# Entry stage of layer 0: a separate landing buffer for the second input-weight block, with the load, split and token-turn order rearranged around it

A Trainium2 kernel in raw Bass, reviewed for correctness before it was run.

## The reference

~~~python
import math
import jax, jax.numpy as jnp
from jax import lax
import numpy as np
D_MODEL = 1024
BATCH = 1
SEQ = 512
DEPTH = 2
N_BRANCH = 4
BRANCH_WIDTH = D_MODEL // 2
POOL_WINDOWS = (2, 4, 8, 16)
POOL_GROUPS = len(POOL_WINDOWS)
POOL_GROUP_DIM = BRANCH_WIDTH // POOL_GROUPS
HGRN_HEAD_DIM = 128
HGRN_HEADS = BRANCH_WIDTH // HGRN_HEAD_DIM
HGRN_CHUNK = 64
GMLP_CHUNK = 128
GMLP_GROUPS = 4
GMLP_GROUP_DIM = BRANCH_WIDTH // GMLP_GROUPS
FOX_HEAD_DIM = 128
FOX_HEADS = BRANCH_WIDTH // FOX_HEAD_DIM
FOX_BLOCK = 128
N_IN = BRANCH_WIDTH * (1 + 4 + 2 + 3) + FOX_HEADS
PEER_HEADS = 8
PEER_N_KEYS = 128
PEER_N_EXPERTS = PEER_N_KEYS * PEER_N_KEYS
PEER_TOPK = 16
PEER_QUERY_DIM = 256
PEER_HALF = PEER_QUERY_DIM // 2
PEER_BLOCK = 128
ALPHA = (2.0 * DEPTH) ** 0.25
BETA = (8.0 * DEPTH) ** -0.25
LN_EPS = 1e-5
RMS_EPS = 1e-6
NEG_BIG = -1e30
kernel_name = "hybrid_pool_hgrn2_gmlp_fox_peer_deepnorm"
def layer_norm(x, g, b):
    xf = x.astype(jnp.float32)
    mu = jnp.mean(xf, -1, keepdims=True)
    var = jnp.mean(jnp.square(xf - mu), -1, keepdims=True)
    return ((xf - mu) * lax.rsqrt(var + LN_EPS) * g + b).astype(x.dtype)
def rms_norm(x, g):
    xf = x.astype(jnp.float32)
    return xf * lax.rsqrt(jnp.mean(jnp.square(xf), -1, keepdims=True) + RMS_EPS) * g
def pool_mixer(p, pool_w, pool_scale):
    B, S, _ = p.shape
    pf = p.astype(jnp.float32)
    cs = jnp.cumsum(pf, axis=1)
    cs = jnp.concatenate([jnp.zeros_like(cs[:, :1]), cs], axis=1)
    t1 = jnp.arange(1, S + 1, dtype=jnp.float32)[None, :, None]
    outs = []
    for g, w in enumerate(POOL_WINDOWS):
        sl = slice(g * POOL_GROUP_DIM, (g + 1) * POOL_GROUP_DIM)
        cg = cs[..., sl]
        lo = jnp.pad(cg[:, :S + 1 - w], ((0, 0), (w - 1, 0), (0, 0)))
        mean = (cg[:, 1:] - lo) / jnp.minimum(t1, float(w))
        outs.append(mean - pf[..., sl])
    d = jnp.stack(outs, axis=2).astype(p.dtype)
    y = jnp.einsum('bsgc,gcd->bsgd', d, pool_w).reshape(B, S, BRANCH_WIDTH)
    return y * pool_scale
def hgrn2_mixer(q, f_raw, i, g, lb, norm_g):
    B, S, _ = q.shape
    H, Dh, C = HGRN_HEADS, HGRN_HEAD_DIM, HGRN_CHUNK
    n = S // C
    zf = f_raw.astype(jnp.float32)
    k = (1.0 - lb) * jax.nn.sigmoid(-zf)
    log_f = jnp.log1p(-k)
    def chunks(z):
        return z.astype(jnp.float32).reshape(B, n, C, H, Dh).transpose(1, 0, 3, 2, 4)
    mask = jnp.tril(jnp.ones((C, C), bool))[None, None, :, :, None]
    def step(state, inp):
        qc, kc, vc, lc = inp
        b = jnp.cumsum(lc, axis=2)
        o_inter = jnp.einsum('bhtk,bhkv->bhtv', qc * jnp.exp(b), state)
        diff = b[:, :, :, None, :] - b[:, :, None, :, :]
        decay = jnp.exp(jnp.where(mask, diff, NEG_BIG))
        a = jnp.einsum('bhtk,bhtsk,bhsk->bhts', qc, decay, kc)
        o = o_inter + jnp.einsum('bhts,bhsv->bhtv', a, vc)
        b_last = b[:, :, -1:, :]
        new_state = jnp.exp(b_last[:, :, 0, :, None]) * state + jnp.einsum(
            'bhsk,bhsv->bhkv', kc * jnp.exp(b_last - b), vc)
        return new_state, o
    s0 = jnp.zeros((B, H, Dh, Dh), jnp.float32)
    _, o = lax.scan(step, s0, (chunks(jax.nn.silu(q.astype(jnp.float32))), chunks(k), chunks(i), chunks(log_f)))
    o = o.transpose(1, 0, 3, 2, 4).reshape(B, S, H, Dh)
    o = rms_norm(o, norm_g).reshape(B, S, BRANCH_WIDTH)
    return (o * jax.nn.silu(g.astype(jnp.float32))).astype(q.dtype)
def gmlp_mixer(u, v, ln_g, ln_b, ws, bs):
    B, S, _ = u.shape
    n = S // GMLP_CHUNK
    u = jax.nn.gelu(u)
    v = layer_norm(jax.nn.gelu(v), ln_g, ln_b)
    vc = v.reshape(B, n, GMLP_CHUNK, GMLP_GROUPS, GMLP_GROUP_DIM)
    ws_causal = ws * jnp.tril(jnp.ones((GMLP_CHUNK, GMLP_CHUNK), ws.dtype))
    s = jnp.einsum('gts,bnsgc->bntgc', ws_causal, vc) + bs.T[None, None, :, :, None]
    return u * s.reshape(B, S, BRANCH_WIDTH)
def fox_mixer(q, k, v, f_logit):
    B, S, _ = q.shape
    H, Dh, Bq = FOX_HEADS, FOX_HEAD_DIM, FOX_BLOCK
    nb = S // Bq
    c = jnp.cumsum(jax.nn.log_sigmoid(f_logit.astype(jnp.float32)), axis=1).transpose(0, 2, 1)
    qh = q.reshape(B, S, H, Dh).transpose(0, 2, 1, 3) * (Dh ** -0.5)
    kh = k.reshape(B, S, H, Dh).transpose(0, 2, 1, 3)
    vh = v.reshape(B, S, H, Dh).transpose(0, 2, 1, 3)
    qb = qh.reshape(B, H, nb, Bq, Dh).transpose(2, 0, 1, 3, 4)
    cb = c.reshape(B, H, nb, Bq).transpose(2, 0, 1, 3)
    pos_k = jnp.arange(S)
    def block(args):
        qi, ci, blk = args
        pos_q = blk * Bq + jnp.arange(Bq)
        logits = jnp.einsum('bhtd,bhsd->bhts', qi.astype(jnp.float32), kh.astype(jnp.float32))
        logits = logits + ci[..., None] - c[:, :, None, :]
        logits = jnp.where(pos_q[:, None] >= pos_k[None, :], logits, NEG_BIG)
        p = jax.nn.softmax(logits, axis=-1)
        return jnp.einsum('bhts,bhsd->bhtd', p.astype(vh.dtype), vh)
    o = lax.map(block, (qb, cb, jnp.arange(nb)))
    return o.transpose(1, 0, 3, 2, 4).reshape(B, S, BRANCH_WIDTH)
def token_mixer_block(x, w_in, b_fox_f, pool_w, pool_scale, lb, hgrn_norm_g,
                      gmlp_ln_g, gmlp_ln_b, gmlp_ws, gmlp_bs, w_gate, b_gate, w_branch, w_out):
    B, S, D = x.shape
    W = BRANCH_WIDTH
    h = jnp.einsum('bsd,dn->bsn', x, w_in)
    splits = [W * j for j in range(1, 11)]
    (p_in, hq, hf, hi, hg, gu, gv, fq, fk, fv, ff) = jnp.split(h, splits, axis=-1)
    a = pool_mixer(p_in, pool_w, pool_scale)
    b = hgrn2_mixer(hq, hf, hi, hg, lb, hgrn_norm_g)
    c = gmlp_mixer(gu, gv, gmlp_ln_g, gmlp_ln_b, gmlp_ws, gmlp_bs)
    d = fox_mixer(fq, fk, fv, ff + b_fox_f)
    br = jnp.stack([a, b, c, d], axis=2)
    gates = jax.nn.sigmoid(jnp.einsum('bsd,dn->bsn', x, w_gate) + b_gate).reshape(B, S, N_BRANCH, D)
    merged = jnp.einsum('bsmw,mwd,bsmd->bsd', br, w_branch, gates)
    return jnp.einsum('bsd,de->bse', merged, w_out)
def peer_ffn(x, wq, keys, u_tab, v_tab):
    B, S, D = x.shape
    T = B * S
    xt = x.reshape(T, D)
    q = jnp.einsum('td,dn->tn', xt, wq).reshape(T, PEER_HEADS, 2, PEER_HALF).astype(jnp.float32)
    s1 = jnp.einsum('thd,hkd->thk', q[:, :, 0], keys[0].astype(jnp.float32))
    s2 = jnp.einsum('thd,hkd->thk', q[:, :, 1], keys[1].astype(jnp.float32))
    v1, i1 = lax.top_k(s1, PEER_TOPK)
    v2, i2 = lax.top_k(s2, PEER_TOPK)
    cand = (v1[..., :, None] + v2[..., None, :]).reshape(T, PEER_HEADS, PEER_TOPK * PEER_TOPK)
    cidx = (i1[..., :, None] * PEER_N_KEYS + i2[..., None, :]).reshape(T, PEER_HEADS, PEER_TOPK * PEER_TOPK)
    top_s, pos = lax.top_k(cand, PEER_TOPK)
    eidx = jnp.take_along_axis(cidx, pos, axis=-1)
    gate = jax.nn.softmax(top_s, axis=-1).astype(x.dtype)
    nblk = T // PEER_BLOCK
    def blk(args):
        xb, eb, gb = args
        hidden = jax.nn.gelu(jnp.einsum('td,thkd->thk', xb, u_tab[eb]))
        return jnp.einsum('thk,thkd->td', gb * hidden, v_tab[eb])
    y = lax.map(blk, (xt.reshape(nblk, PEER_BLOCK, D),
                      eidx.reshape(nblk, PEER_BLOCK, PEER_HEADS, PEER_TOPK),
                      gate.reshape(nblk, PEER_BLOCK, PEER_HEADS, PEER_TOPK)))
    return y.reshape(B, S, D)
def setup_inputs(seed: int = 0) -> dict:
    key = jax.random.key(seed)
    ks = jax.random.split(key, 24)
    f32 = jnp.float32
    L, D, W = DEPTH, D_MODEL, BRANCH_WIDTH
    def nrm(k, shape, scale):
        return jax.random.normal(k, shape, f32) * scale
    return {
        "x": nrm(ks[0], (BATCH, SEQ, D), 1.0),
        "w_in": nrm(ks[1], (L, D, N_IN), D ** -0.5),
        "b_fox_f": nrm(ks[2], (L, FOX_HEADS), 0.1),
        "pool_w": nrm(ks[3], (L, POOL_GROUPS, POOL_GROUP_DIM, POOL_GROUP_DIM), POOL_GROUP_DIM ** -0.5),
        "pool_scale": 1.0 + nrm(ks[4], (L, W), 0.02),
        "hgrn_lb_logits": nrm(ks[5], (L, W), 0.1),
        "hgrn_norm_g": 1.0 + nrm(ks[6], (L, HGRN_HEAD_DIM), 0.02),
        "gmlp_ln_g": 1.0 + nrm(ks[7], (L, W), 0.02),
        "gmlp_ln_b": nrm(ks[8], (L, W), 0.02),
        "gmlp_ws": nrm(ks[9], (L, GMLP_GROUPS, GMLP_CHUNK, GMLP_CHUNK), 0.02),
        "gmlp_bs": 1.0 + nrm(ks[10], (L, GMLP_GROUPS, GMLP_CHUNK), 0.01),
        "w_gate": nrm(ks[11], (L, D, N_BRANCH * D), D ** -0.5),
        "b_gate": nrm(ks[12], (L, N_BRANCH * D), 0.02),
        "w_branch": nrm(ks[13], (L, N_BRANCH, W, D), BETA * W ** -0.5),
        "w_out": nrm(ks[14], (L, D, D), BETA * D ** -0.5),
        "ln1_g": 1.0 + nrm(ks[15], (L, D), 0.02),
        "ln1_b": nrm(ks[16], (L, D), 0.02),
        "peer_wq": nrm(ks[17], (L, D, PEER_HEADS * PEER_QUERY_DIM), D ** -0.5),
        "peer_keys": nrm(ks[18], (L, 2, PEER_HEADS, PEER_N_KEYS, PEER_HALF), PEER_HALF ** -0.5),
        "peer_u": nrm(ks[19], (L, PEER_N_EXPERTS, D), D ** -0.5),
        "peer_v": nrm(ks[20], (L, PEER_N_EXPERTS, D), BETA),
        "ln2_g": 1.0 + nrm(ks[21], (L, D), 0.02),
        "ln2_b": nrm(ks[22], (L, D), 0.02),
    }
def reference(x, w_in, b_fox_f, pool_w, pool_scale, hgrn_lb_logits, hgrn_norm_g, gmlp_ln_g, gmlp_ln_b,
              gmlp_ws, gmlp_bs, w_gate, b_gate, w_branch, w_out, ln1_g, ln1_b, peer_wq, peer_keys,
              peer_u, peer_v, ln2_g, ln2_b):
    p_lb = jax.nn.softmax(hgrn_lb_logits.astype(jnp.float32), axis=0)
    lower_bounds = jnp.cumsum(p_lb, axis=0) - p_lb[0]
    for l in range(DEPTH):
        mix = token_mixer_block(x, w_in[l], b_fox_f[l], pool_w[l], pool_scale[l], lower_bounds[l],
                                hgrn_norm_g[l], gmlp_ln_g[l], gmlp_ln_b[l], gmlp_ws[l], gmlp_bs[l],
                                w_gate[l], b_gate[l], w_branch[l], w_out[l])
        x = layer_norm(ALPHA * x + mix, ln1_g[l], ln1_b[l])
        ffn = peer_ffn(x, peer_wq[l], peer_keys[l], peer_u[l], peer_v[l])
        x = layer_norm(ALPHA * x + ffn, ln2_g[l], ln2_b[l])
    return x
_drawn_inputs = setup_inputs
def setup_inputs(seed=0):
    import zlib
    import numpy as np
    out = dict(_drawn_inputs(seed))
    spreads = {}
    factors = {'b_fox_f': 3.092,
     'pool_scale': 3.573,
     'hgrn_lb_logits': 8.0,
     'hgrn_norm_g': 4.133,
     'gmlp_ln_g': 29.332,
     'gmlp_ln_b': 29.96,
     'gmlp_bs': 14.59,
     'b_gate': 4.354}
    for name, (base, spread) in spreads.items():
        noise = np.random.default_rng([zlib.crc32(name.encode()), seed]).standard_normal(out[name].shape)
        drawn = base * np.exp(spread * noise) if base else spread * noise
        out[name] = __import__('jax').numpy.asarray(drawn.astype(out[name].dtype))
    for name, factor in factors.items():
        out[name] = (out[name] * factor).astype(out[name].dtype)
    return out
~~~

## The kernel before

This version passed the check below.

Parts that the change does not touch are left out, as marked.

~~~python
import math
from contextlib import ExitStack
import concourse.bass as bass
from concourse import mybir
F32 = mybir.dt.float32
F32R = mybir.dt.float32r
U32 = mybir.dt.uint32
U16 = mybir.dt.uint16
ALU = mybir.AluOpType
ACT = mybir.ActivationFunctionType
AX = mybir.AxisListType.X
ds = bass.ds
P = 128
D_MODEL = 1024
SEQ = 512
DEPTH = 2
KT = D_MODEL // P
NT = SEQ // P
W = D_MODEL // 2
WT = W // P
POOL_WINDOWS = (2, 4, 8, 16)
PEER_HEADS = 8
TOPK = 16
PAIRS = PEER_HEADS * TOPK
N_LISTS = 2 * PEER_HEADS
ALPHA = (2.0 * DEPTH) ** 0.25
LN_EPS = 1e-5
RMS_EPS = 1e-6
NEG_BIG = -1e30
LOWEST = -3.0e38
FOX_SCALE = float(P) ** -0.5
LEVELS = (64, 32, 16, 8)
FORGET_ROWS = (0, 32, 64, 96)
DIAG = 8
EC = 4
NG = P // EC
FAR = P
TD = SEQ - FAR
DT = TD // P
TB = 32
NTB = TD // TB
AHEAD_ROUTE = 12
AHEAD_SPREAD = 3
SPLIT_AHEAD = 2
NG_AHEAD = AHEAD_ROUTE + AHEAD_SPREAD
NG_FULL = NG - NG_AHEAD
GATES_EARLY = 6
GATES_AHEAD = 16
N_EXPERTS = P * P
RING = 5
FAR_DOTS = (13,) * 8 + (12,) * 2
FAR_PER_GROUP = FAR_DOTS + (13,) * 6 + (4,) * 11 + (3,) * 2 + (0,) * 2
WIDE = 4
N_CAND = WIDE * TOPK + (TOPK - WIDE) * WIDE
T_POOL, T_HQ, T_GU, T_FQ, T_HF, T_FK = range(6)
N_HI, N_HG, N_GV, N_FV = range(4)
W_IN_ORDER = (0, 1, 5, 7, 2, 8, 3, 4, 6, 9)
def make_link(eng, sem, start=0):
# ... lines 59 to 64 left out
    return link
def as_f32(v):
    return v.bitcast(F32)
def matmul_split(nc, out, lhsT, rhs, first, last):
# ... lines 69 to 71 left out
    return nc.tensor.matmul(out, ll, rh, start=False, stop=last)
def matmul_high(nc, out, high, rhs, first):
    rh, rl = rhs
    nc.tensor.matmul(out, high, rl, start=first, stop=False)
    nc.tensor.matmul(out, high, rh, start=False, stop=False)
def build_program(nc, a):
    with ExitStack() as whole:
        class Signals:
            def __init__(self):
                self.named, self.held = {}, ExitStack()
            def __call__(self, name):
                if name not in self.named:
                    self.named[name] = self.held.enter_context(nc.semaphore(name))
# ... lines 85 to 92 left out
        def sb(ctx, name, shape, dt=F32, side="left"):
            n = layers_seen[name] = layers_seen.get(name, -1) + 1
            return ctx.enter_context(nc.sbuf_tensor(f"{name}_{n}" if n else name, shape, dt, side=side))
        bank = [whole.enter_context(nc.psum_tensor(f"bank{i}", [P, 512], F32)) for i in range(8)]
# ... lines 97 to 184 left out
        class Norm:
# ... lines 186 to 219 left out
            def turn(self, t):
                for half in range(2):
# ... lines 222 to 225 left out
                    tr.then_inc(self.s["turned"], 1)
            def high(self, act, t):
                for half in range(2):
                    act.wait_ge(self.s["turned"], 2 * t + half + 1)
                    nc.scalar.activation(xh[:, 4 * half:4 * half + 4, t * P:(t + 1) * P],
                                         bank[2 * t + half][:].rearrange("p (q n) -> p q n", q=4), ACT.Copy).then_inc(self.s["high_done"], 1)
            def low(self, dve, t):
                for half in range(2):
                    part = (slice(None), slice(4 * half, 4 * half + 4), slice(t * P, (t + 1) * P))
                    dve.wait_ge(self.s["high_done"], 2 * t + half + 1)
                    nc.vector.tensor_tensor(xl[part], bank[2 * t + half][:].rearrange("p (q n) -> p q n", q=4), as_f32(xh[part]),
                                            ALU.subtract).then_inc(self.s["low_done"], 1)
        def project_sems():
            return dict(loaded=[sem(f"pj_w_loaded{r}") for r in range(2)], w_high=sem("pj_w_high"), w_low=sem("pj_w_low"),
                        mm_done=sem("pj_mm_done"), kept=(sem("pj_kept_a"), sem("pj_kept_v")))
        def enter_stage(layer, projT, projN, w_ff, ffT, peer_before, load_next, first_block):
            n_T, n_N = 3, 2
            n_pairs = n_T + n_N
            with ExitStack() as ctx:
                raw = first_block[0].rearrange("p (r k n) -> p r k n", r=2, n=512)
                wh, wl = ([v.rearrange("p (k n) -> p k n", n=512), sb(ctx, name, [P, KT, 512], F32R)[:]]
                          for name, v in zip(("in_wh", "in_wl"), first_block[1:]))
                lbl, lb_work, lb_exp = (sb(ctx, n, [P, c, WT]) for n, c in (("lb_logits", DEPTH), ("lb_work", 4), ("lb_exp", DEPTH)))
                sh = sb(ctx, "in_sh", [P, KT, WT], F32R)
                sl = sb(ctx, "in_sl", [P, KT, WT], F32R)
                early = projT[:].rearrange("p b q n -> p (b q n)")
                parts = [early[:, D_MODEL * i:D_MODEL * j] for i, j in ((0, 3), (3, 5), (5, 6), (6, 7))]
                norm = Norm(ctx, "in", parts[0].rearrange("p (t d) -> p t d", d=D_MODEL),
                            parts[1].rearrange("p (t d) -> p t d", d=D_MODEL), parts[2], parts[3], rows_at=(1, 64))
                s, pj = norm.s, project_sems()
                loaded, w_high, w_low, mm_done, kept = (pj[n] for n in ("loaded", "w_high", "w_low", "mm_done", "kept"))
                small_in, small_h, small_l = sem("pj_small_in"), sem("pj_small_h"), sem("pj_small_l")
                x_in = [sem(f"ln_in{t}") for t in range(NT)]
                once = {n: sem(f"cn_{n}") for n in ("ident_done", "dve_chain", "pool_chain", "lb_in", "lb_shift", "lb_expd", "rc_seed")}
                def block_of(j, b):
                    return 2 * n_T + b if j == 0 else 2 * n_T + 2 + b
                with nc.Block() as block:
                    @block.sync
                    def _(sp):
                        def load(j, b):
                            for r in range(2):
                                if 2 * j + b:
                                    sp.wait_ge(w_low, 4 * j + 2 * b + r - 1)
                                sp.dma_start(raw[:, r], a["w_in"][layer, block_of(j, b)][:, 4 * r:4 * r + 4, :]).then_inc(loaded[r], 16)
                        def store(t):
                            if layer:
                                sp.wait_ge(s["x_ready"], t + 1)
                                sp.dma_start(a["x_res"][:, t], norm.tokens(t)).then_inc(s["x_out"], 16)
                        if layer:
                            sp.dma_start(norm.g_row, a["ln2_g"][layer - 1].partition_broadcast(P)).then_inc(s["rows_in"], 16)
                            sp.dma_start(norm.b_row, a["ln2_b"][layer - 1].partition_broadcast(P)).then_inc(s["rows_in"], 16)
                            for t in range(1, NT):
                                sp.dma_start(norm.tokens(t), a["x_mid"][:, t - 1]).then_inc(x_in[t], 16)
                        else:
                            for t in range(NT):
                                sp.dma_start(norm.tokens(t), a["x"].rearrange("o (t p) d -> p (o t) d", p=P)[:, t]).then_inc(x_in[t], 16)
                                if t == 0:
                                    load(0, 0)
                            sp.dma_start(lbl[:], a["hgrn_lb_logits"]).then_inc(once["lb_in"], 16)
                            load(0, 1)
                        store(1)
                        sp.dma_start(w_ff[:], a["w_ff"][layer]).then_inc(small_in, 16)
                        for r in range(2):
                            sp.wait_ge(w_low, 3 + r)
                            sp.dma_start(raw[:, r], a["w_in"][layer, 0][:, 4 * r:4 * r + 4, :]).then_inc(loaded[r], 16)
                        store(2)
                        store(3)
                        for r in range(2):
                            sp.wait_ge(w_low, 5 + r)
                            sp.dma_start(raw[:, r], a["w_in"][layer, 1][:, 4 * r:4 * r + 4, :]).then_inc(loaded[r], 16)
                        with sp.Fori(0, n_T - 1) as i:
                            for b in range(2):
                                for r in range(2):
                                    sp.wait_ge(w_low, 4 * i + 2 * b + r + 7)
                                    sp.dma_start(raw[:, r], a["w_in"][layer, 2 * i + b + 2][:, 4 * r:4 * r + 4, :]).then_inc(loaded[r], 16)
                        for b in range(2):
                            load(n_pairs - 1, b)
                        if layer:
                            sp.wait_ge(s["x_out"], 16 * NT)
                        sp.wait_ge(s["turned"], 2)
                        load_next(sp)
                    @block.tensor
                    def _(pe):
                        def turn(t):
                            if layer:
                                pe.wait_ge(s["x_ready"], t + 1)
                            else:
                                if t == 0:
                                    pe.wait_ge(once["ident_done"], 1)
                                pe.wait_ge(x_in[t], 16)
                            norm.turn(t)
                        def first(t, b):
                            tok = slice(t * P, (t + 1) * P)
# ... lines 319 to 362 left out
                    def pairs_after_first(eng, split, copy, scaled, parity):
                        def out(j, b, dst, first, copy=copy):
                            for n in range(4 * b + parity, 4 * b + 4, 2):
                                eng.wait_ge(mm_done, 8 * j + n + 1)
                                copy(dst[:, 2 * (j - first) + n // 4, n % 4, :], bank[n][:]).then_inc(kept[parity], 1)
                        if layer:
                            eng.wait_ge(s["x_out"], 16 * NT)
                        with eng.Fori(1, n_T) as j:
                            out(j, 0, projT, 1)
                            split(j + 1, 0)
                            out(j, 1, projT, 1)
                            split(j + 1, 1)
                        out(n_T, 0, projT, 1)
                        split(n_pairs - 1, 0)
                        out(n_T, 1, projT, 1, scaled)
                        split(n_pairs - 1, 1)
                        for b in range(2):
                            out(n_pairs - 1, b, projN, n_pairs - 2)
                    @block.scalar
                    def _(act):
                        def copy(o, i):
                            return nc.scalar.activation(o, i, ACT.Copy)
                        def scaled(o, i):
                            return nc.scalar.activation(o, i, ACT.Copy, scale=FOX_SCALE)
                        def high(j, b):
                            if isinstance(j, int) and j == 1:
                                act.wait_ge(mm_done, 7 + b)
                            elif not isinstance(j, int) or j:
                                act.wait_ge(mm_done, 8 * j + 4 * b - 4)
                            for r in range(2):
                                act.wait_ge(loaded[r], 32 * j + 16 * b + 16)
                                nc.scalar.activation(wh[b][:, 4 * r:4 * r + 4, :], raw[:, r], ACT.Copy).then_inc(w_high, 1)
                        for t in range(NT):
                            if layer and t:
                                norm.root(act, t)
                            if t < 2 and layer == 0:
                                high(0, t)
                            elif t == 0:
                                high(0, 1)
                            if layer == 0 or t:
                                norm.high(act, t)
                            if t:
                                keep_first(act, copy, 0, t - 1)
                        high(1, 0)
                        keep_first(act, copy, 0, NT - 1)
                        high(1, 1)
                        if layer == 0:
                            constants(nc, None, None, act, once, lbl, lb_work, lb_exp)
                        pairs_after_first(act, high, copy, scaled, 0)
                        act.wait_ge(small_in, 16)
                        nc.scalar.activation(sh[:], w_ff[:], ACT.Copy).then_inc(small_h, 1)
                    @block.vector
                    def _(dve):
                        link = make_link(dve, s["chain"])
                        def copy(o, i):
                            return nc.vector.tensor_copy(o, i)
                        def scaled(o, i):
                            return nc.vector.tensor_scalar(o, i, FOX_SCALE, None, ALU.mult)
                        def low(j, b):
                            for r in range(2):
                                dve.wait_ge(w_high, 4 * j + 2 * b + r + 1)
                                nc.vector.tensor_tensor(wl[b][:, 4 * r:4 * r + 4, :], raw[:, r], as_f32(wh[b][:, 4 * r:4 * r + 4, :]),
                                                        ALU.subtract).then_inc(w_low, 1)
                        for t in range(NT):
                            if layer and t:
                                dve.wait_ge(x_in[t], 16)
                                norm.normalize(dve, link, t, add=True)
                            if t < 2 and layer == 0:
                                low(0, t)
                            elif t == 0:
                                low(0, 1)
                            if layer == 0 or t:
                                norm.low(dve, t)
                            if t:
                                keep_first(dve, copy, 1, t - 1)
                        low(1, 0)
                        keep_first(dve, copy, 1, NT - 1)
                        low(1, 1)
                        if layer == 0:
                            constants(nc, None, dve, None, once, lbl, lb_work, lb_exp)
                        pairs_after_first(dve, low, copy, scaled, 1)
                        dve.wait_ge(small_h, 1)
                        nc.vector.tensor_tensor(sl[:], w_ff[:], as_f32(sh[:]), ALU.subtract).then_inc(small_l, 1)
                        dve.wait_ge(mm_done, 8 * n_pairs + 1)
                        nc.vector.tensor_copy(ffT[:], bank[0][0:WT, :])
                    @block.gpsimd
                    def _(pool):
                        if layer == 0:
                            constants(nc, pool, None, None, once, lbl, lb_work, lb_exp)
                        else:
                            pool.dma_reset()
                            peer_before.clear(pool)
        def query_stage(layer, merged, early, keys, mixed, qT, load_next, raw, wo_in):
            with ExitStack() as ctx:
                wh = sb(ctx, "qs_wh", [P, KT * D_MODEL], F32R)
                wl = sb(ctx, "qs_wl", [P, KT * D_MODEL], F32R)
                wo_raw, wo_h, wo_l = (v[:].rearrange("p (k n) -> p k n", n=D_MODEL) for v in (raw, wh, wl))
                wq_raw = raw[:].rearrange("p (r k n) -> p r k n", r=2, n=512)
                wq_h, wq_l = (v[:].rearrange("p (b k n) -> p b k n", b=2, n=512) for v in (wh, wl))
                mh, ml = mixed[:, 0], mixed[:, 1]
                rows = [keys[:, 8 * i:8 * i + 8, :].rearrange("p l n -> p (l n)") for i in range(2)]
                norm = Norm(ctx, "qs", early[:, 0:DT, :], early[:, DT:DT + 2, :], *rows)
# ... lines 465 to 470 left out
                with nc.Block() as block:
                    @block.sync
                    def _(sp):
                        sp.dma_start(x_far[:], x_dram[:, 0]).then_inc(x_in, 16)
                        for j in range(2, 4):
                            sp.wait_ge(wo_low, 2 * j - 2)
                            sp.dma_start(wo_raw[:, j % 2 * 2:j % 2 * 2 + 2, :], a["w_out"][layer, :, 2 * j:2 * j + 2, :]).then_inc(wo_in[j], 16)
                        sp.dma_start(early[:, 0:DT, :], x_dram[:, 1:]).then_inc(x_in, 16)
                        sp.dma_start(norm.g_row, a["ln1_g"][layer].partition_broadcast(P)).then_inc(s["rows_in"], 16)
                        sp.dma_start(norm.b_row, a["ln1_b"][layer].partition_broadcast(P)).then_inc(s["rows_in"], 16)
                        def load(n):
                            for r in range(2):
                                if n == 0:
                                    sp.wait_ge(wo_low, 6 + 2 * r)
                                else:
                                    sp.wait_ge(w_low, 2 * n + r - 1)
                                sp.dma_start(wq_raw[:, r], a["peer_wq"][layer, n][:, 4 * r:4 * r + 4, :]).then_inc(loaded[r], 16)
                        def store(t):
                            sp.wait_ge(s["x_ready"], t + 1)
# ... lines 490 to 500 left out
                    def _(pe):
                        def first_projection():
                            for k in range(KT):
# ... lines 504 to 506 left out
                                for left, right, low in ((mh, wo_h, None), (ml, wo_h, mixed_low), (mh, wo_l, wo_low)):
                                    if low is not None:
                                        pe.wait_ge(low, k + 1)
                                    for j in range(4):
                                        t, half = j // 2, j % 2
# ... lines 512 to 565 left out
                    def _(act):
                        def copy(o, i):
                            return nc.scalar.activation(o, i, ACT.Copy)
                        def high(i, b):
                            if i:
                                act.wait_ge(mm_done, 4 * b + 4)
# ... lines 572 to 575 left out
                            for r in range(2):
                                act.wait_ge(loaded[r], 32 * i + 16 * b + 16)
                                nc.scalar.activation(wq_h[:, b, 4 * r:4 * r + 4, :], wq_raw[:, r], ACT.Copy).then_inc(w_high, 1)
                        nc.scalar.activation(mh[:, 0, :], merged[:, 0, :], ACT.Copy).then_inc(wo_high, 1)
                        for k in range(1, KT):
                            nc.scalar.activation(mh[:, k, :], merged[:, k, :], ACT.Copy)
                            act.wait_ge(wo_in[k // 2], 16)
                            nc.scalar.activation(wo_h[:, k, :], wo_raw[:, k % 4, :], ACT.Copy).then_inc(wo_high, 1)
                        norm.root(act, 0)
                        norm.root(act, 1)
# ... lines 586 to 599 left out
                    def _(dve):
                        link = make_link(dve, s["chain"])
                        def copy(o, i):
                            return nc.vector.tensor_copy(o, i)
                        def low(i, b, parts=range(2)):
                            for r in parts:
                                dve.wait_ge(w_high, 4 * i + 2 * b + r + 1)
                                nc.vector.tensor_tensor(wq_l[:, b, 4 * r:4 * r + 4, :], wq_raw[:, r], as_f32(wq_h[:, b, 4 * r:4 * r + 4, :]),
                                                        ALU.subtract).then_inc(w_low, 1)
# ... lines 609 to 615 left out
                        for k in range(KT):
                            dve.wait_ge(wo_high, k + 1)
                            nc.vector.tensor_tensor(ml[:, k, :], merged[:, k, :], as_f32(mh[:, k, :]), ALU.subtract).then_inc(mixed_low, 1)
                            if k == 0:
                                dve.wait_ge(wo_first, 1)
# ... lines 621 to 642 left out
        for layer in range(DEPTH):
            with ExitStack() as upper:
# ... lines 645 to 675 left out
                def first_u(stage, group):
                    def load(sp, r):
                        half = slice(EC // 2 * r, EC // 2 * (r + 1))
                        sp.dma_start(ur[:, half], a["peer_u"][layer, group, :, half]).then_inc(peer(f"{stage}_u_in{r}"), 16)
# ... lines 680 to 709 left out
def merge_stage(nc, a, layer, sb, sem, bank, projT, xh, xl, spare, merged, wo_raw, wo_in, clear_entered):
    KW = KT + WT
    with ExitStack() as ctx:
# ... lines 713 to 743 left out
        THIRD_AT = KT + 1
        first_full = projT[:, 4:6].rearrange("p j h t -> p j (h t)")[:, :, 0:KW * P].rearrange("p j (k n) -> p j k n", n=P)
        def raw_of(n, b):
            if isinstance(n, int) and n < 2:
                return spare[:].rearrange("p (b k n) -> p b k n", b=2, n=P)[:, n]
# ... lines 749 to 759 left out
        with nc.Block() as block:
            @block.sync
            def _(sp):
                sp.dma_start(b_gate[:], a["b_gate"][layer]).then_inc(bias_in, 16)
                def load(n, m, dt, b):
                    sp.dma_start(raw[:, b, needed(n)], a["w_merge"][layer, m, dt, :, needed(n)]).then_inc(loaded[b], 16)
                def load_logits(n):
                    sp.dma_start(gate[:, n % 2, :], a["gate_logits"][n]).then_inc(logits_in[n % 2], 16)
# ... lines 768 to 795 left out
            def _(pe):
                pe.sem_inc(br_mm, 2)
                for m in range(4):
                    if m:
                        pe.wait_ge(br_low, branches_rounded(m))
                    def multiply(n, dt, b):
                        if isinstance(n, int) and n == 0:
                            pe.wait_ge(w_high, 1)
                            for k in range(WT):
                                pe.wait_ge(br_high, k + 1)
# ... lines 806 to 813 left out
                        if isinstance(n, int) and n == GATES_AHEAD:
                            pe.wait_ge(w_high, n + 1)
                            pe.wait_ge(gated, n + 1)
                            for k in range(KT):
# ... lines 818 to 837 left out
            def _(act):
                act.sem_inc(gated, 2)
                def split_branch(m, parts=None):
# ... lines 841 to 843 left out
                    for part in parts:
                        nc.scalar.activation(brh[:, m % 2, part], projT[:, m, part], ACT.Copy).then_inc(br_high, 1)
                def high(n, b):
                    act.wait_ge(br_mm, n + 1)
                    if isinstance(n, int) and n in (GATES_AHEAD, GATES_AHEAD + 1):
                        act.wait_ge(full_in[b], 16)
                    else:
                        act.wait_ge(loaded[b], round_of(n, b))
                    nc.scalar.activation(wh[:, b, needed(n)], raw_of(n, b), ACT.Copy).then_inc(w_high, 1)
                high(0, 0)
                split_branch(0)
                high(1, 1)
                act.wait_ge(bias_in, 16)
                for m in range(4):
                    if m in (0, 2):
                        split_branch(m + 1)
                    def sigmoids(n, dt, b, last=False):
# ... lines 861 to 863 left out
                        else:
                            act.wait_ge(gate_mm, n + 1 - GATES_AHEAD)
                            act.wait_ge(prods, n + 1)
                        nc.scalar.activation(gate[:, b, :], gate[:, b, :] if here else bank[b][:], ACT.Sigmoid, bias=b_gate[:, dt, m:m + 1] if isinstance(dt, int) else b_gate[:, ds(dt, 1), m]).then_inc(gated, 1)
                        if not last:
                            high(n + 2, b)
# ... lines 870 to 880 left out
            def _(dve):
                V = nc.vector
# ... lines 883 to 885 left out
                def split_branch(m, k=None):
                    if m == 2:
                        dve.wait_ge(br_high, WT + 2 + k)
                        V.tensor_tensor(brl[:, 0, k], projT[:, 2, k], as_f32(brh[:, 0, k]), ALU.subtract).then_inc(br_low, 1)
                        return
                    if m:
                        dve.wait_ge(br_high, branches_rounded(m))
                        V.tensor_tensor(brl[:, m % 2], projT[:, m], as_f32(brh[:, m % 2]), ALU.subtract).then_inc(br_low, 1)
                        return
                    for k in range(WT):
                        dve.wait_ge(br_high, k + 1)
                        V.tensor_tensor(brl[:, 0, k], projT[:, 0, k], as_f32(brh[:, 0, k]), ALU.subtract).then_inc(br_low, 1)
                def low(n, b):
                    dve.wait_ge(w_high, n + 1)
                    V.tensor_tensor(wl[:, b, needed(n)], raw_of(n, b), as_f32(wh[:, b, needed(n)]),
                                    ALU.subtract).then_inc(w_low, 1)
# ... lines 902 to 930 left out
class HiddenAhead:
# ... lines 932 to 944 left out
    def load(self, sp, n, r):
        H = EC // 2
# ... lines 947 to 949 left out
    def store(self, sp, n, r):
        H = EC // 2
        sp.wait_ge(self.h_act, EC * n + H * r + H + 4)
        sp.dma_start(self.a["hidden"][self.first + n, :, H * r:H * r + H], self.hid[:, H * r:H * r + H]).then_inc(self.h_out[r], 16)
    def load_for_next_stage(self, sp, groups, r):
        H = EC // 2
        sp.wait_ge(self.u_low, EC * groups + H * r + H)
        self.load_next(sp, r)
    def loads_and_stores(self, sp, groups):
# ... lines 959 to 967 left out
        for r in range(2):
            sp.wait_ge(self.h_out[r], 16 * groups + 16)
    def high(self, act, n, c):
        act.wait_ge(self.u_in[c // (EC // 2)], 16 * n + 16)
        act.wait_ge(self.h_mm, EC * n + c + 1)
        self.nc.scalar.activation(self.uh[:, c], self.ur[:, c], ACT.Copy).then_inc(self.u_high, 1)
    def low(self, eng, n, c):
        eng.wait_ge(self.u_high, EC * n + c + 1)
        eng.tensor_tensor(self.ul[:, c], self.ur[:, c], as_f32(self.uh[:, c]), ALU.subtract).then_inc(self.u_low, 1)
    def multiply(self, pe, n, c, part=slice(0, KT)):
        xh, xl = self.x
# ... lines 979 to 986 left out
    def high_for_next(self, act, c):
        act.wait_ge(self.next_in, 16)
        act.wait_ge(self.h_mm, EC * self.groups + c + 1)
        self.nc.scalar.activation(self.uh[:, c], self.ur[:, c], ACT.Copy).then_inc(self.next_high, 1)
    def low_for_next(self, eng, c):
        eng.wait_ge(self.next_high, c + 1)
        eng.tensor_tensor(self.ul[:, c], self.ur[:, c], as_f32(self.uh[:, c]), ALU.subtract).then_inc(self.next_low, 1)
    def multiply_for_next(self, pe, c):
        xh, xl = self.x
# ... lines 996 to 1005 left out
class Far:
# ... lines 1007 to 1034 left out
    def weigh(self, dve):
        V = self.nc.vector
# ... lines 1037 to 1046 left out
def route_stage(nc, a, layer, sb, sem, bank, qT, keys, x, u, load_next, ident, iota_row, rowT, colT, gateT, far):
    H, K = PEER_HEADS, TOPK
    with ExitStack() as ctx:
# ... lines 1050 to 1076 left out
        LEAD = 2
        PER_TILE = EC * AHEAD_ROUTE // NT
        EXP_AT = 3 * PER_TILE // 4
        TURN_AT = PER_TILE // 2
# ... lines 1081 to 1083 left out
        with nc.Block() as block:
# ... lines 1085 to 1135 left out
            def _(act):
                def keep_scores(t):
                    act.wait_ge(sc_free, t + 1)
                    for j in range(4):
                        act.wait_ge(scored, 4 * t + j + 1)
                        nc.scalar.activation(sc[:, 4 * j:4 * j + 4, :].rearrange("p q n -> p (q n)"), bank[j][:],
                                             ACT.Copy).then_inc(sc_ready, 1)
                def gelu_and_next(act, n, c):
                    ahead.gelu(act, n, c)
# ... lines 1145 to 1151 left out
                def keep_pairs(t):
                    act.wait_ge(turned, 3 * t + 3)
                    for j, dst in enumerate((rowT, colT, gateT)):
                        nc.scalar.activation(dst[:, (t - 1) * P:t * P], bank[3][:, j * P:(j + 1) * P], ACT.Copy).then_inc(taken, 1)
                act.sem_inc(sc_ready, 4)
                act.sem_inc(taken, 3)
# ... lines 1158 to 1180 left out
            def _(dve):
                V = nc.vector
# ... lines 1183 to 1266 left out
def spread_stage(nc, a, layer, sb, sem, bank, x, u, load_next, iota_row, rowT, colT, gateT):
    STEP = 16
    with ExitStack() as ctx:
# ... lines 1270 to 1282 left out
        TURNS = TB // STEP
        STEPS = NTB * TURNS
        CHUNKS = EC * AHEAD_SPREAD
# ... lines 1286 to 1294 left out
        with nc.Block() as block:
# ... lines 1296 to 1347 left out
            def _(act):
# ... lines 1349 to 1355 left out
                def body(n):
# ... lines 1357 to 1359 left out
                    for g in range(4):
                        act.wait_ge(spread, 4 * n + g + 5)
                        nc.scalar.activation(stage[:, b, :, q * STEP + 4 * g:q * STEP + 4 * g + 4],
                                             bank[g][:].rearrange("p (t c) -> p c t", t=4), ACT.Copy).then_inc(kept, 1)
                        if g == 1 and n + 1 < STEPS:
                            one_hot_rows(n + 1)
# ... lines 1366 to 1391 left out
def experts_stage(nc, a, layer, sb, sem, bank, xh, xl, u, far, storing, projected, closing_norm, first_block, pj):
    V, A = nc.vector, nc.scalar.activation
    H = EC // 2
    with ExitStack() as ctx:
# ... lines 1396 to 1398 left out
        G = sb(ctx, "G", [P, NTB, EC, TB])
# ... lines 1400 to 1435 left out
        with nc.Block() as block:
            @block.sync
            def _(sp):
# ... lines 1439 to 1476 left out
                def load_w(block, r):
                    sp.dma_start(next_raw[:, r], a["w_in"][layer + 1, block][:, 4 * r:4 * r + 4, :]).then_inc(pj["loaded"][r], 16)
                def load_closing():
                    sp.wait_ge(far_done, 1)
# ... lines 1481 to 1561 left out
            def _(act):
                act.sem_inc(h_act, 4)
                def split_u(n, c):
                    act.wait_ge(u_in[c // H], 16 * n + 16)
                    act.wait_ge(h_mm, EC * n + c + 1)
                    A(uh[:, c], ur[:, c], ACT.Copy).then_inc(u_high, 1)
                def gelu(n, b, c):
                    act.wait_ge(h_mm, EC * n + c + 5)
# ... lines 1570 to 1572 left out
                def split_w(n, b, c):
                    if c == 0:
                        act.wait_ge(y_mm, 2 * n + 2)
                    act.wait_ge(w_mul, EC * n + c + 5)
                    A(wh[:, b, c, :], hid[:, b, c, :], ACT.Copy).then_inc(w_high, 1)
                def split_v(n, r):
                    act.wait_ge(v_in[r], 16 * n + 16)
                    act.wait_ge(y_mm, 2 * n + r + 3)
                    for c in range(0, EC, 2):
                        A(vh[:, c:c + 2, cols(r)], vr[:, c:c + 2, cols(r)], ACT.Copy).then_inc(v_high, 1)
                def first_period(n, before):
                    b = 1 - before
# ... lines 1585 to 1630 left out
                else:
                    norm.high(act, 0)
                    for r in range(2):
                        act.wait_ge(pj["loaded"][r], 16)
                        A(next_high[:, 4 * r:4 * r + 4, :], next_raw[:, r], ACT.Copy).then_inc(pj["w_high"], 1)
            @block.vector
            def _(dve):
# ... lines 1638 to 1642 left out
                def split_u(n, c):
                    dve.wait_ge(u_high, EC * n + c + 1)
                    V.tensor_tensor(ul[:, c], ur[:, c], as_f32(uh[:, c]), ALU.subtract).then_inc(u_low, 1)
                def times_gates(n, c):
                    if c == 0:
# ... lines 1648 to 1654 left out
                def weights_low(n, c):
                    dve.wait_ge(w_high, EC * n + c + 1)
                    V.tensor_tensor(wl[:, n % 2, c, :], hid[:, n % 2, c, :], as_f32(wh[:, n % 2, c, :]), ALU.subtract).then_inc(w_low, 1)
                def split_v(n, r):
                    for c in range(0, EC, 2):
# ... lines 1660 to 1710 left out
                else:
                    norm.low(dve, 0)
                    for r in range(2):
                        dve.wait_ge(pj["w_high"], r + 1)
                        V.tensor_tensor(next_low[:, 4 * r:4 * r + 4, :], next_raw[:, r], as_f32(next_high[:, 4 * r:4 * r + 4, :]),
                                        ALU.subtract).then_inc(pj["w_low"], 1)
def mixer_stage(nc, a, layer, sb, sem, mg_loaded, bank, x, spare, projT, projN, ffT, ident, ident_r, lvl_mask, neg_mask, head_sel,
                pool_rc, scan_keep, one_minus_lb, minus_rest, fmax, fsum):
    V = nc.vector
    NL = len(LEVELS)
    with ExitStack() as ctx:
# ... lines 1722 to 1773 left out
        UNITS = WT * NT
# ... lines 1775 to 1792 left out
        def high_gate(act, n):
            act.wait_ge(gl_in[n % 2], 16 * (n // 2) + 16)
            if n >= 2:
                act.wait_ge(gl_mm, n - 1)
            nc.scalar.activation(gl_wh[:, n % 2], raw_gate(n), ACT.Copy).then_inc(gl_high, 1)
        def low_gate(dve, n):
            dve.wait_ge(gl_high, n + 1)
            nc.vector.tensor_tensor(gl_wl[:, n % 2], raw_gate(n), as_f32(gl_wh[:, n % 2]), ALU.subtract).then_inc(gl_low, 1)
        def bank_of_gate(n):
            return bank[n % 2] if n < GATES_EARLY else bank[3]
# ... lines 1803 to 1825 left out
        def keep_gate(act, n):
            act.wait_ge(gl_mm, n + 1)
            if n >= 2:
                act.wait_ge(gl_out[n % 2], 16 * (n // 2))
            nc.scalar.activation(gl_kept[:, n % 2, :], bank_of_gate(n)[:], ACT.Copy).then_inc(gl_ready, 1)
            if n + 2 < GATES_AHEAD:
                high_gate(act, n + 2)
        with nc.Block() as block:
# ... lines 1834 to 2007 left out
            def _(act):
                A = nc.scalar.activation
# ... lines 2010 to 2299 left out
def kernel(**inputs):
# ... lines 2301 to 2303 left out
    L = DEPTH
# ... lines 2305 to 2334 left out
    a = {n: nc.dram_tensor(f"{n}_dram", x.shape, mybir.dt.from_np(x.dtype), kind="ExternalInput").ap() for n, x in arrays.items()}
    a["gates"] = nc.dram_tensor("gates_scratch", (P, NG, NTB, EC, TB), F32, kind="Internal").ap()
    a["gate_logits"] = nc.dram_tensor("gate_logits_scratch", (GATES_AHEAD, P, SEQ), F32, kind="Internal").ap()
    a["hidden"] = nc.dram_tensor("hidden_scratch", (NG_AHEAD, P, EC, TD), F32, kind="Internal").ap()
    a["x_res"] = nc.dram_tensor("x_res_scratch", (P, NT, D_MODEL), F32, kind="Internal").ap()
    a["x_mid"] = nc.dram_tensor("x_mid_scratch", (P, DT, D_MODEL), F32, kind="Internal").ap()
    a["out"] = nc.dram_tensor("out_dram", (1, SEQ, D_MODEL), F32, kind="ExternalOutput").ap()
# ... lines 2342 to 2345 left out
~~~

## The change

In layer 0 the second block of `w_in` no longer waits for the first block to leave `raw`. It is loaded at once into `second`, the last 4096 columns of `projT`, which the stage does not fill until its last transposed pair. `raw_of` points the high and low splits at that buffer, which has its own pair of semaphores, and an added `sem_inc` keeps the later counts on `loaded` unchanged. ScalarE and VectorE now take the turned first token tile before the weights, so TensorE can start earlier.

~~~diff
--- before.py
+++ after.py
@@ -256,8 +256,12 @@
                 loaded, w_high, w_low, mm_done, kept = (pj[n] for n in ("loaded", "w_high", "w_low", "mm_done", "kept"))
                 small_in, small_h, small_l = sem("pj_small_in"), sem("pj_small_h"), sem("pj_small_l")
                 x_in = [sem(f"ln_in{t}") for t in range(NT)]
                 once = {n: sem(f"cn_{n}") for n in ("ident_done", "dve_chain", "pool_chain", "lb_in", "lb_shift", "lb_expd", "rc_seed")}
+                second = early[:, 2 * KT * 512:3 * KT * 512].rearrange("p (r k n) -> p r k n", r=2, n=512)
+                second_in = [sem(f"pj_second_in{r}") for r in range(2)]
+                def raw_of(j, b):
+                    return second if layer == 0 and isinstance(j, int) and (j, b) == (0, 1) else raw
                 def block_of(j, b):
                     return 2 * n_T + b if j == 0 else 2 * n_T + 2 + b
                 with nc.Block() as block:
                     @block.sync
@@ -280,12 +284,16 @@
                             for t in range(NT):
                                 sp.dma_start(norm.tokens(t), a["x"].rearrange("o (t p) d -> p (o t) d", p=P)[:, t]).then_inc(x_in[t], 16)
                                 if t == 0:
                                     load(0, 0)
+                                    for r in range(2):
+                                        sp.dma_start(second[:, r], a["w_in"][layer, block_of(0, 1)][:, 4 * r:4 * r + 4, :]).then_inc(second_in[r], 16)
                             sp.dma_start(lbl[:], a["hgrn_lb_logits"]).then_inc(once["lb_in"], 16)
-                            load(0, 1)
                         store(1)
                         sp.dma_start(w_ff[:], a["w_ff"][layer]).then_inc(small_in, 16)
+                        if layer == 0:
+                            for r in range(2):
+                                sp.sem_inc(loaded[r], 16)
                         for r in range(2):
                             sp.wait_ge(w_low, 3 + r)
                             sp.dma_start(raw[:, r], a["w_in"][layer, 0][:, 4 * r:4 * r + 4, :]).then_inc(loaded[r], 16)
                         store(2)
@@ -389,18 +397,23 @@
                                 act.wait_ge(mm_done, 7 + b)
                             elif not isinstance(j, int) or j:
                                 act.wait_ge(mm_done, 8 * j + 4 * b - 4)
                             for r in range(2):
-                                act.wait_ge(loaded[r], 32 * j + 16 * b + 16)
-                                nc.scalar.activation(wh[b][:, 4 * r:4 * r + 4, :], raw[:, r], ACT.Copy).then_inc(w_high, 1)
+                                if raw_of(j, b) is second:
+                                    act.wait_ge(second_in[r], 16)
+                                else:
+                                    act.wait_ge(loaded[r], 32 * j + 16 * b + 16)
+                                nc.scalar.activation(wh[b][:, 4 * r:4 * r + 4, :], raw_of(j, b)[:, r], ACT.Copy).then_inc(w_high, 1)
                         for t in range(NT):
                             if layer and t:
                                 norm.root(act, t)
-                            if t < 2 and layer == 0:
-                                high(0, t)
-                            elif t == 0:
+                            if layer == 0 and t == 0:
+                                norm.high(act, 0)
+                                high(0, 0)
                                 high(0, 1)
-                            if layer == 0 or t:
+                            elif layer and t == 0:
+                                high(0, 1)
+                            if t:
                                 norm.high(act, t)
                             if t:
                                 keep_first(act, copy, 0, t - 1)
                         high(1, 0)
@@ -420,19 +433,21 @@
                             return nc.vector.tensor_scalar(o, i, FOX_SCALE, None, ALU.mult)
                         def low(j, b):
                             for r in range(2):
                                 dve.wait_ge(w_high, 4 * j + 2 * b + r + 1)
-                                nc.vector.tensor_tensor(wl[b][:, 4 * r:4 * r + 4, :], raw[:, r], as_f32(wh[b][:, 4 * r:4 * r + 4, :]),
+                                nc.vector.tensor_tensor(wl[b][:, 4 * r:4 * r + 4, :], raw_of(j, b)[:, r], as_f32(wh[b][:, 4 * r:4 * r + 4, :]),
                                                         ALU.subtract).then_inc(w_low, 1)
                         for t in range(NT):
                             if layer and t:
                                 dve.wait_ge(x_in[t], 16)
                                 norm.normalize(dve, link, t, add=True)
-                            if t < 2 and layer == 0:
-                                low(0, t)
-                            elif t == 0:
+                            if layer == 0 and t == 0:
+                                norm.low(dve, 0)
+                                low(0, 0)
                                 low(0, 1)
-                            if layer == 0 or t:
+                            elif layer and t == 0:
+                                low(0, 1)
+                            if t:
                                 norm.low(dve, t)
                             if t:
                                 keep_first(dve, copy, 1, t - 1)
                         low(1, 0)
~~~

## The check

The check is the build for the chip, then a run in the instruction-level simulator with its race detector on. The run must end, and the outputs must be finite and agree with the reference within bounds. The ways it can end:

A. it passes
B. a data race: two accesses to the same memory (SBUF, PSUM or DRAM) that nothing orders, a PSUM bank conflict among them
C. a semaphore race: a wait that different increments can meet, or an increment or clear that is not ordered with a wait and can change what the wait sees
D. deadlock or hang: instructions wait on each other for ever, whether the build finds the cycle, the simulator stops, or the run times out
E. NaN or inf turns up in an output or on the way
F. wrong values: finite, but they differ from the reference by more than the check allows
G. a read of memory that was never written or still holds another tile's data, or an access out of bounds
H. the build refuses the kernel: no space, an operand or instruction that the hardware rules do not allow, or a check of the builder such as low-precision accumulation
I. the chip stops the program with an error

## The review, before the run

**Space of `second`.** `early` is the flattened `projT`. The `parts` end at 7 × 1024 = 7168, and `second` spans 8192 to 12288. The two are disjoint. `second` covers exactly `projT` blocks 4 and 5, if `projT` holds six blocks of 4 × 512 columns, as the `T_` indices suggest.

**Reuse of `second`.** `pairs_after_first` writes blocks 4 and 5 only at `j = n_T`, through `2 * (j - first) + n // 4`. Those copies wait on `mm_done` above 24. The matmuls behind that count need splits made long after `low(0, 1)`, so both readers of `second` are finished. Safe.

**`second_in[r]`.** Each has one DMA of 16 and one wait for 16. VectorE reads `second` after `w_high` 3 and 4, which follow ScalarE's wait. Safe. In layer 1 `raw_of` always gives `raw`, and no wait touches the new semaphores.

**Reordered splits.** ScalarE runs `norm.high(act, 0)`, `high(0, 0)`, `high(0, 1)`; VectorE mirrors this. `w_high` and `w_low` still count 1, 2 for block 0 and 3, 4 for block 1. `high_done` keeps its numbers. `turn(0)` needs only `ident_done` and `x_in[0]`, and `high(0, 1)` needs only its DMA. No cycle is visible, though part of the TensorE code is omitted.

**Reuse of `raw`.** The first load of pair 1 waits for `w_low` of `3 + r`, later than the `1 + r` that frees `raw[:, r]`. Safe.

**`loaded[r]`, totals.** `load(0, 0)` gives 16, the new `sp.sem_inc(loaded[r], 16)` gives 16, and pair 1 block 0 gives 16, making 48. `high(1, 0)` waits for 32 + 16 = 48. The totals agree.

**`loaded[r]`, order.** This place deserves the least trust. In layer 0 `load(0, 0)` has no wait, because `if 2 * j + b` is false, and its DMAs are asynchronous. SyncE then issues the two `second` loads, three token tiles, `lbl` and `w_ff`. `store(1)` does nothing in layer 0. Then comes `sp.sem_inc(loaded[r], 16)`.

No wait stands between issuing the first DMA and that increment. The increment is therefore unordered with the DMA's own 16.

ScalarE's `high(0, 0)` waits with `act.wait_ge(loaded[r], 32 * j + 16 * b + 16)`, which is 16. Either source can meet it. Each half of `raw` is 128 × 2048 × 4 B = 1 MiB. By the Trainium skill's DMA page, such a transfer takes several microseconds, about 2 of them fixed. SyncE can issue the remaining DMAs and run the increment sooner than that.

The wait can then pass while `raw[:, r]` is still being written. The same page says only the full increment of a transfer shows that its data has landed, and here those 16 counts can come from elsewhere. A mix of partial DMA counts and the manual 16 also passes.

The removed `load(0, 1)` was safe because it held `sp.wait_ge(w_low, 1 + r)` before adding the second 16. That proved ScalarE had already used the first 16. The replacement drops this proof. The next line, `sp.wait_ge(w_low, 3 + r)`, would supply it, but it comes after the increment.

Running `norm.high` first may delay ScalarE until the data happens to be there. That is timing, not order, and a detector that follows order should object. The first complaint should be the ambiguous wait on `loaded`. The resulting unordered read of `raw` against the DMA write is the other way it could be named, and a read of unwritten NaN bytes is a third.

**Numerics and operands.** The same copy and subtract forms run on the same shapes. Nothing new.

Chances: A 7%, B 17%, C 67%, D 2%, E 2%, F 1%, G 2%, H 2%, I 0%.

Forecast: C.

## The result

The version failed with a semaphore race.

~~~text
SemaphoreRace: Activation (I-862) waits for semaphore $111 pj_w_loaded0 >= 16, which can be met by SP (I-53) (incremented it to 16) and also by SP (I-62) (incremented it to 32): on hardware the wait may pass after either.
~~~

## The repair

A later version passed the same check. Against the failing version:

~~~diff
--- before.py
+++ after.py
@@ -284,21 +284,18 @@
                             for t in range(NT):
                                 sp.dma_start(norm.tokens(t), a["x"].rearrange("o (t p) d -> p (o t) d", p=P)[:, t]).then_inc(x_in[t], 16)
                                 if t == 0:
                                     load(0, 0)
                                     for r in range(2):
                                         sp.dma_start(second[:, r], a["w_in"][layer, block_of(0, 1)][:, 4 * r:4 * r + 4, :]).then_inc(second_in[r], 16)
                             sp.dma_start(lbl[:], a["hgrn_lb_logits"]).then_inc(once["lb_in"], 16)
                         store(1)
                         sp.dma_start(w_ff[:], a["w_ff"][layer]).then_inc(small_in, 16)
-                        if layer == 0:
-                            for r in range(2):
-                                sp.sem_inc(loaded[r], 16)
                         for r in range(2):
                             sp.wait_ge(w_low, 3 + r)
                             sp.dma_start(raw[:, r], a["w_in"][layer, 0][:, 4 * r:4 * r + 4, :]).then_inc(loaded[r], 16)
                         store(2)
                         store(3)
                         for r in range(2):
                             sp.wait_ge(w_low, 5 + r)
                             sp.dma_start(raw[:, r], a["w_in"][layer, 1][:, 4 * r:4 * r + 4, :]).then_inc(loaded[r], 16)
                         with sp.Fori(0, n_T - 1) as i:
@@ -394,18 +391,20 @@
                             return nc.scalar.activation(o, i, ACT.Copy, scale=FOX_SCALE)
                         def high(j, b):
                             if isinstance(j, int) and j == 1:
                                 act.wait_ge(mm_done, 7 + b)
                             elif not isinstance(j, int) or j:
                                 act.wait_ge(mm_done, 8 * j + 4 * b - 4)
                             for r in range(2):
                                 if raw_of(j, b) is second:
                                     act.wait_ge(second_in[r], 16)
+                                elif layer == 0 and not (isinstance(j, int) and j == 0):
+                                    act.wait_ge(loaded[r], 32 * j + 16 * b)
                                 else:
                                     act.wait_ge(loaded[r], 32 * j + 16 * b + 16)
                                 nc.scalar.activation(wh[b][:, 4 * r:4 * r + 4, :], raw_of(j, b)[:, r], ACT.Copy).then_inc(w_high, 1)
                         for t in range(NT):
                             if layer and t:
                                 norm.root(act, t)
                             if layer == 0 and t == 0:
                                 norm.high(act, 0)
                                 high(0, 0)
~~~

## Which parts matter

Each of these was run through the same check:

- only the part of the repair at lines 293 to 295 (from `if layer == 0:`) of the failing version: deadlocked ("DeadlockException: Deadlock detected! / simulate(): machine quiescent with 44 timeline(s) still parked — deadlock: /   core 0 I-1037: parked on SemWait { wait: SyncWait { sync_type: semaphore, id: 113, ant_name: Some("pj_w_high"), wait_mode: sem_ge_imm, wait_value: Some(5), wait_reg: None }, receive_overhead_ns: 7 }")
- only the part of the repair at lines 403 to 403 (from `else:`) of the failing version: failed with a semaphore race, as before

## Why

**The fault.** In layer 0 the failing version adds 16 to `loaded[r]` from SyncE without ordering that increment after the use of the first DMA's 16:

- `load(0, 0)` issues `sp.dma_start(raw[:, r], ...).then_inc(loaded[r], 16)`. Its guard `if 2 * j + b:` is false, so no wait precedes it. It completes asynchronously.
- Later SyncE runs `sp.sem_inc(loaded[r], 16)` under `if layer == 0:`. No wait lies between the two.

ScalarE's `high(0, 0)` waits with `act.wait_ge(loaded[r], 32 * j + 16 * b + 16)`, which is 16 for `j = b = 0`. Either source supplies 16 alone.

**Matching the message.** The tool names `pj_w_loaded0 >= 16`, with SP I-53 and I-62. Suppose I-53 is the `r = 0` DMA of `load(0, 0)` and SyncE's numbers run on:

- 54 is the `r = 1` half of `load(0, 0)`.
- 55 and 56 are the `second` loads.
- 57 to 59 are token tiles 1 to 3.
- 60 is `lbl` and 61 is `w_ff`; `store(1)` emits nothing in layer 0.
- 62 is the `sem_inc` on `loaded[0]`.

The count fits exactly, though the tool prints no source lines. The next DMA on `loaded[0]` comes after `sp.wait_ge(w_low, 3 + r)`, so it cannot be the rival.

The removed `load(0, 1)` also added 16, but only after waiting for `w_low` of `1 + r`. VectorE raises that after ScalarE has passed the wait in question. Replacing a guarded DMA by a bare increment kept the total and lost the order.

**The repair.** It has two parts.

- Deleting the three `sem_inc` lines removes the rival increment.
- The added `elif` lowers later layer-0 waits on `loaded[r]` to `32 * j + 16 * b`, because block (0, 1) no longer adds to that semaphore.

The count then closes. `load(0, 0)` gives 16 and pair 1 block 0 brings it to 32, which is what `high(1, 0)` now asks. The increment to 32 is issued after `w_low` reaches `3 + r`, when `high(0, 0)` is done. The increment to 48 is issued after `w_low` reaches `5 + r`, when `high(1, 0)` has used its half. This cures the fault, since each of these waits has one possible source.

**The runs of parts.** The `elif` alone races as before, because the `sem_inc` is still there. The deletion alone deadlocks. The places in code order are these:

- SyncE has issued pair 1 block 0 and stands at `sp.wait_ge(w_low, 5 + r)`, with `r = 0`.
- ScalarE, after its loop over `t`, stands in `high(1, 0)`, wanting `loaded[0]` of 48 and holding 32.
- VectorE, after its own loop, stands in `low(1, 0)`, wanting `w_high` of `4 * 1 + 0 + 0 + 1 = 5`.

VectorE waits for ScalarE, ScalarE for SyncE's next load, and SyncE for VectorE's `w_low`. The printed `pj_w_high` wait value 5 agrees. The excerpt does not say which engine I-1037 belongs to, and TensorE's waits are partly left out.

So this repair needs both of its parts. `second`, `second_in` and the reordered splits stay unchanged in the passing version and are not the cause.

Moving each `sem_inc` behind `sp.wait_ge(w_low, 3 + r)` should also order it; not run.

**Not settled.** The message gives 16 to I-53 and 32 to I-62. It does not show that the simulated read of `raw` ever saw incomplete data.

## On a chip

It could do harm: the manual 16, or that plus part of the DMA's count, can let `high(0, 0)` copy `raw` before its 1 MiB half has landed, which can give wrong layer-0 weights with no error. This rests on the code and on the Trainium skill's DMA page, which says only a transfer's full count shows landed data. No chip run is shown, and `norm.high(act, 0)` running first may hide it.

## The review in hindsight

The review was right and named the pair the tool reported. The deciding step was "No wait stands between issuing the first DMA and that increment." It did not stop at the matching total of 48. It asked which increments could meet the first wait of 16, and compared the new line with the `w_low` wait that the removed `load(0, 1)` had carried.

It also ranked the outcomes correctly, putting the ambiguous wait ahead of the resulting data race on `raw`. Its clearance of `second`, `second_in` and the split order is borne out, since these lines stand unchanged in the version that passed.

No real flaw shows. It counted the bare increment into the 48 that `high(1, 0)` wants, but did not add that deleting it alone would stall that wait at 32 of 48; the run of that part deadlocked.

## What to carry to other kernels

When a load moves to another buffer or semaphore, recount the old semaphore and re-check which increments can meet each wait; a correct total does not prove a correct order. A bare `sem_inc` put in place of a DMA's increment needs the order that the DMA's own wait gave, so check what now stands between it and each earlier wait on that semaphore. If the increment is dropped instead, lower every later threshold that counted it in the same change, because here each half alone raced or deadlocked.
